# A change to a kernel

A Trainium2 kernel in Tile. Each change is traced through the code before it is run; then its result is given, and at the end why.

## The inputs

From the reference program:

~~~python
D_MODEL = 1024
BATCH = 1
SEQ = 256
DEPTH = 1
GLA_HEADS = 4
GLA_DK = 64
GLA_DV = 128
GLA_GATE_RANK = 16
GLA_GATE_TEMP = 16.0
GLA_CHUNK = 64
SWA_HEADS = 8
SWA_KV_HEADS = 2
SWA_HEAD_DIM = 64
SWA_WINDOW = 128
SWA_BLOCK = 128
PEER_HEADS = 8
PEER_N_KEYS = 128
PEER_N_EXPERTS = PEER_N_KEYS * PEER_N_KEYS
PEER_QUERY_DIM = 256
PEER_TOPK = 16
PEER_TOKEN_BLOCK = 128
RMS_EPS = 1e-6
GLA_QK_WIDTH = GLA_HEADS * GLA_DK
GLA_WIDTH = GLA_HEADS * GLA_DV
SWA_WIDTH = SWA_HEADS * SWA_HEAD_DIM
SWA_KV_WIDTH = SWA_KV_HEADS * SWA_HEAD_DIM
MIX_WIDTH = GLA_WIDTH + SWA_WIDTH
IN_WIDTH = 2 * GLA_QK_WIDTH + GLA_WIDTH + GLA_GATE_RANK + GLA_WIDTH + SWA_WIDTH + 2 * SWA_KV_WIDTH
DEPTH_2 = 2
N_HEADS = 8
HEAD_DIM = D_MODEL // N_HEADS
Q_LORA = 256
KV_LORA = 128
IDX_HEADS = 8
IDX_DIM = 64
IDX_TOPK_MAX = 256
N_KV_GROUPS = 2
HEADS_PER_GROUP = N_HEADS // N_KV_GROUPS
CMP_LEN = 32
CMP_STRIDE = 16
CMP_HID = 256
SLC_BLK = 64
N_SLC_MAX = 16
WIN = 512
D_FF = 4 * D_MODEL
Q_BLK = 128
def setup_inputs(seed=0):
    out = dict(first_inputs(seed))
    for name, value in second_inputs(seed + 1).items():
        if name != "x":
            out[name + "_2"] = value
    return out
def setup_inputs(seed=0):
    import zlib
    import numpy as np
    out = dict(_drawn_inputs(seed))
    spreads = {}
    factors = {'norm2_g': 3.291,
     'b_gla_alpha': 2.944,
     'gla_norm_g': 3.818,
     'swa_norm_g': 3.269,
     'g_attn_2': 2.708,
     'g_mlp_2': 15.709,
     'a_g_q_lat_2': 3.11,
     'a_g_kv_lat_2': 8.0,
     'a_g_k_idx_2': 3.164,
     'g_kv_shared_2': 200.0,
     'cmp_pos_k_2': 28.37,
     'g_final_2': 175.449,
     'cmp_pos_v_2': 64.0}
    for name, (base, spread) in spreads.items():
        noise = np.random.default_rng([zlib.crc32(name.encode()), seed]).standard_normal(out[name].shape)
        drawn = base * np.exp(spread * noise) if base else spread * noise
        out[name] = __import__('jax').numpy.asarray(drawn.astype(out[name].dtype))
    for name, factor in factors.items():
        out[name] = (out[name] * factor).astype(out[name].dtype)
    return out
~~~

## The kernel

This version passes the check below. Parts that the changes do not touch are left out, as marked.

~~~python
import functools
import itertools
from contextlib import ExitStack
import numpy as np
import concourse.bass as bass
import concourse.tile as tile
from concourse import mybir
F32 = mybir.dt.float32
F32R = mybir.dt.float32r
U32 = mybir.dt.uint32
AF = mybir.ActivationFunctionType
ALU = mybir.AluOpType
# ... lines 13 to 15 left out
P = 128
T = 256
D = 1024
KC = D // P
# ... lines 20 to 36 left out
class Kernel:
    def __init__(self, ctx, tc, ins):
        self.tc, self.nc, self.ins = tc, tc.nc, ins
        self.ctx = ctx
        self.cpool = ctx.enter_context(tc.tile_pool(name="consts", bufs=1))
        self.ring = ctx.enter_context(tc.tile_pool(name="ring", bufs=1))
        self.small = ctx.enter_context(tc.tile_pool(name="small", bufs=4))
        self.psum = ctx.enter_context(tc.tile_pool(name="psum", bufs=8, space=PSUM))
# ... lines 45 to 75 left out
    def weight(self, name, *idx, last=False):
        n = self.used
        assert self.order[n][:2] == (name, idx), (self.order[n], name, idx)
        self.prefetch(1 if last else 1 + self.ahead)
        if last:
# ... lines 81 to 92 left out
    def load(self, pool, src, shape, name, dtype=F32, **kw):
        t = pool.tile(shape, dtype, name=name, **kw)
        self.nc.sync.dma_start(t, src)
        return t
    def bcast_row(self, pool, src, n, name, **kw):
        return self.load(pool, bass.AP(tensor=src.tensor, offset=src.offset, ap=[[0, P], [1, n]]), [P, n], name, **kw)
    def sumsq(self, src, out, scale=1.0):
        n = src.shape[-1]
        junk = self.small.tile([P, 512], F32, name="sq_junk", tag="sq_junk", bufs=1)
        self.nc.scalar.activation(junk[:, :n], src, AF.Square, scale=scale, accum_out=out)
# ... lines 103 to 106 left out
    def rstd(self, ssq, n, cols):
        v = self.small.tile([P, 4], F32, name="rstd_v")
        self.nc.vector.tensor_scalar(v[:, :cols], ssq, 1.0 / n, EPS, op0=ALU.mult, op1=ALU.add)
        return self.power(v[:, :cols], cols)
    def x_meansq(self, x=None, eps=EPS, tts=(0, 1)):
# ... lines 112 to 120 left out
        nc.vector.tensor_scalar(v, v, 1.0 / D, eps, op0=ALU.mult, op1=ALU.add)
# ... lines 122 to 137 left out
    def scaled_split(self, p, gain, out, k):
        nc = self.nc
        hi, lo = out
        for kk in range(2):
            c = gain[:, kk:kk + 1]
            nc.scalar.activation(hi[:, k + kk], p[:, kk], AF.Copy, scale=c)
            nc.vector.scalar_tensor_tensor(lo[:, k + kk], p[:, kk], c, hi[:, k + kk].bitcast(F32),
                                           op0=ALU.mult, op1=ALU.subtract)
    def modulated_T(self, pool, steps, gs, shift, out, natural):
        nc = self.nc
        hi, lo = out
        xr = pool.tile([P, 2, D], F32, name="x_normed")
        ps = []
        def meansq(tt):
            ms = self.x_meansq(tts=(tt,))
            return self.power(ms, 1)
        def norm(tt, r):
            if tt == 0:
                nc.vector.tensor_scalar(xr[:, tt], self.x[:, tt], r, None, op0=ALU.mult)
            else:
                nc.vector.tensor_scalar(xr[:, tt, :512], self.x[:, tt, :512], r, None, op0=ALU.mult)
                nc.scalar.activation(xr[:, tt, 512:], self.x[:, tt, 512:], AF.Copy, scale=r)
            for k in range(KC):
                if tt == 0 and k % 2 == 0:
                    ps.append(self.ps().rearrange("p (k t) -> p k t", k=2))
                nc.tensor.transpose(ps[k // 2][:, k % 2, tt * P:(tt + 1) * P], xr[:, tt, k * P:(k + 1) * P], self.ident)
        low = []
        for tt, h in steps:
            if (tt, h) == (1, 0):
                r = meansq(0)
                self.prefetch(1, low)
            elif (tt, h) == (1, 1):
                norm(0, r)
        norm(1, meansq(1))
        low.pop()()
        full = {}
        for k in range(0, KC + 2, 2):
            if k < KC:
                f = full[k] = pool.tile([P, 2, T], F32, name="h_full", tag="h_full", bufs=4)
                p, g, s = ps[k // 2], gs[:, k:k + 2], shift[:, k:k + 2]
                nc.scalar.activation(f[:, 0], p[:, 0], AF.Identity, scale=g[:, 0:1], bias=s[:, 0:1])
                nc.vector.tensor_scalar(f[:, 1], p[:, 1], g[:, 1:2], s[:, 1:2], op0=ALU.mult, op1=ALU.add)
            if k:
                self.split(full[k - 2], hi[:, k - 2:k], lo[:, k - 2:k])
        def back():
            for tt, h in itertools.product(range(2), range(2)):
                p = self.ps()
                for k in range(4):
                    f = full[4 * h + k - k % 2][:, k % 2]
                    nc.tensor.transpose(p[:, k * P:(k + 1) * P], f[:, tt * P:(tt + 1) * P], self.ident)
                (nc.vector.tensor_copy if h else nc.scalar.copy)(natural[:, tt, h * 512:(h + 1) * 512], p)
        return back
# ... lines 190 to 202 left out
    def stationary_steps(self, name, tiles, hT, evac):
        tiles = [j if isinstance(j, tuple) else (j,) for j in tiles]
        for j0 in range(0, len(tiles), 2):
            js = tiles[j0:j0 + 2]
            p = self.ps().rearrange("p (j t) -> p j t", j=2)
            for i, j in enumerate(js):
                hi, lo = self.weight(name, *j)
                for k in range(KC):
                    s = slice(k * P, (k + 1) * P)
                    self.mm3(p[:, i], (hi[:, s], lo[:, s]), (hT[0][:, k], hT[1][:, k]), k == 0, k == KC - 1)
# ... lines 213 to 216 left out
    def stationary(self, name, tiles, hT, evac, fill=lambda: None):
        for _ in self.stationary_steps(name, tiles, hT, evac):
            fill()
    def moving_steps(self, name, chunks, hT, evac, calm=None):
        p = [[self.ps() for _ in range(2)] for _ in range(2)]
        for n, c in enumerate(chunks):
            idx = c if isinstance(c, tuple) else (c,)
            w = self.weight(name, *idx, last=n >= len(chunks) - (calm or self.calm))
            last = self.moving_step(p, (hT[0][:, idx[-1]], hT[1][:, idx[-1]]), n, len(chunks), w)
            if n < len(chunks) - 1:
                yield
            for tt, h in last:
                evac(tt, h, p[tt][h])
                yield tt, h
    def moving(self, name, chunks, hT, evac):
        for _ in self.moving_steps(name, chunks, hT, evac):
            pass
    def moving_step(self, p, x, k, n, w):
# ... lines 235 to 239 left out
        def products(tt, h, kk, a, b):
            x, w = parts[kk]
            self.nc.tensor.matmul(p[tt][h], x[a][:, tt * P:(tt + 1) * P], w[b][:, h * 512:(h + 1) * 512],
                                  start=(kk == 0 and a == 0 and b == 0), stop=(kk == n - 1 and a == 1))
        if k < n - 1:
            for tt, (a, b), h in itertools.product(range(2), passes, range(2)):
                products(tt, h, k, a, b)
            return ()
        def banks():
            for tt, h in itertools.product(range(2), range(2)):
                for kk, (a, b) in itertools.product((k - 1, k), passes):
                    products(tt, h, kk, a, b)
                yield tt, h
        return banks()
    def add_to_x(self, tt, h, p, scale=None):
        s = slice(h * 512, (h + 1) * 512)
        if scale is None:
            self.nc.vector.tensor_add(self.x[:, tt, s], self.x[:, tt, s], p)
        else:
            self.nc.vector.scalar_tensor_tensor(self.x[:, tt, s], p, scale[:, tt:tt + 1], self.x[:, tt, s],
                                                op0=ALU.mult, op1=ALU.add)
    def col_to_row(self, col, n):
        p = self.ps()
        for k in range(n // P):
            self.nc.tensor.transpose(p[:, k * P:(k + 1) * P], col[:, k:k + 1].to_broadcast([P, P]), self.ident)
        return p[:, :n]
    def gated_add(self, pool, out, x, p, gate):
        t = pool.tile([P, 512], F32, name="gated", tag="gated", bufs=2)
        self.nc.vector.tensor_mul(t, p, gate)
        self.nc.vector.tensor_add(out, x, t)
    def ada_dot(self, pool, j, bufs):
        nc = self.nc
        w = pool.tile([P, D], F32, name="w_ada", tag="w_ada", bufs=bufs)
        nc.sync.dma_start(w, self.ins["w_ada"][j])
# ... lines 274 to 279 stand in the diff
                for i in range(2):
# ... lines 281 to 293 stand in the diff
        nc.sync.dma_start(self.ident, ins["c_ident"])
        for tt in range(2):
            nc.sync.dma_start(self.x[:, tt], ins["x"][tt])
        nc.sync.dma_start(b_ada, ins["b_ada"])
        nc.sync.dma_start(g12, ins["norm_g"])
        nc.sync.dma_start(self.wal, ins["w_gla_alpha"])
        bal = ins["b_gla_alpha"]
        nc.sync.dma_start(self.bal, bass.AP(tensor=bal.tensor, offset=bal.offset, ap=[[0, P], [1, T]]))
        b1 = tmp.tile([P, KC], F32, name="b_scale")
        nc.vector.tensor_scalar(b1, b_ada[:, KC:2 * KC], 1.0, None, op0=ALU.add)
        r = self.power(self.x_meansq(), 2)
        diag = tmp.tile([P, 2, P], F32, name="diag_r")
        for tt in range(2):
            nc.vector.tensor_scalar(diag[:, tt], self.ident, r[:, tt:tt + 1], None, op0=ALU.mult)
        out = [self.ps().rearrange("p (j t) -> p j t", j=2) for _ in range(4)]
        px = [self.ps().rearrange("p (k t) -> p k t", k=2) for _ in range(KC // 2)]
        def columns(k):
            self.ada_dot(tmp, KC + k, 8)
            self.ada_dot(tmp, k, 8)
            gs, shift = self.mod[:, KC + k:KC + k + 1], self.mod[:, k:k + 1]
            nc.vector.scalar_tensor_tensor(gs, gs, b1[:, k:k + 1], g12[:, 0, k:k + 1], op0=ALU.add, op1=ALU.mult)
            nc.vector.tensor_add(shift, shift, b_ada[:, k:k + 1])
            for tt in range(2):
                nc.tensor.matmul(px[k // 2][:, k % 2, tt * P:(tt + 1) * P], self.x[:, tt, k * P:(k + 1) * P], diag[:, tt],
                                 start=True, stop=True)
        full = [tmp.tile([P, 2, T], F32, name=f"h_full{i}") for i in range(KC // 2)]
        def products(k):
            f = full[k // 2][:, k % 2]
            nc.scalar.activation(f, px[k // 2][:, k % 2], AF.Identity, scale=self.mod[:, KC + k:KC + k + 1],
                                 bias=self.mod[:, k:k + 1])
            w = self.whole_weight("w_in_a", k)
            for j in range(8):
                nc.tensor.matmul(out[j // 2][:, j % 2], w[:, j * P:(j + 1) * P], f, start=(k == 0 and j % 2 == 0),
                                 stop=(k == KC - 1 and j % 2 == 1))
            if k % 2:
                self.split(full[k // 2], hT[0][:, k - 1:k + 1], hT[1][:, k - 1:k + 1])
        columns(0)
        for k in range(KC):
            if k < KC - 1:
                columns(k + 1)
            products(k)
        self.prefetch(2)
        return out
    def mod_col(self, s):
        return self.mod[:, s * KC:(s + 1) * KC]
    def scale_gain(self, s, gain):
        m = self.mod_col(s)
        self.nc.vector.scalar_tensor_tensor(m, m, 1.0, gain, op0=ALU.add, op1=ALU.mult)
        return m
    def gate_row(self, pool, s, name):
        row = pool.tile([P, D], F32, name=name)
        for h in range(2):
# ... lines 346 to 355 stand in the diff
            nc.scalar.activation(self.cact, self.cact, AF.Silu)
            self.mod = self.cpool.tile([P, 48], F32, name="mod")
            self.b_ada = self.cpool.tile([P, 48], F32, name="b_ada")
            hT = self.pair(hpool, "hT")
            g12 = pool.tile([P, 2, KC], F32, name="norm_g")
            self.wal = pool.tile([16, T], F32, name="wal")
            self.bal = pool.tile([P, T], F32, name="bal")
            with tc.tile_pool(name="mod_h", bufs=1, side="right", reuse_waits="tile") as tmp:
                first = self.first_products(tmp, g12, hT)
            qT = pool.tile([P, 2, T], F32, name="gq")
            kT = pool.tile([P, 2, T], F32, name="gk")
            sqT = pool.tile([P, 4, T], F32, name="sq")
            skT = pool.tile([P, T], F32, name="sk")
            svT = pool.tile([P, T], F32, name="svT")
            alr = pool.tile([16, T], F32, name="alr")
            v = pool.tile([P, 2, 512], F32, name="gv")
            r = pool.tile([P, 2, 512], F32, name="gr")
            y = pool.tile([P, 2, D], F32, name="ycat")
            def evac(js, p):
                for i, j in enumerate(js):
                    q = p[:, i]
                    if j == 0:
                        nc.vector.tensor_copy(alr, q[:16])
                    elif j < 3:
                        nc.scalar.activation(qT[:, j - 1], q, AF.Copy, scale=0.125)
                    elif j < 5:
                        nc.vector.tensor_copy(kT[:, j - 3], q)
                    elif j == 5:
                        nc.scalar.copy(skT, q)
                    elif j == 6:
                        nc.scalar.copy(svT, q)
                    else:
                        nc.scalar.activation(sqT[:, j - 7], q, AF.Copy, scale=0.125)
            def evac_m(tt, h, p):
                if h == 0:
                    nc.vector.tensor_copy(v[:, tt], p)
                else:
# ... lines 393 to 430 stand in the diff
            with tc.manual_schedule(engines={mybir.EngineType.DVE, mybir.EngineType.Activation}):
                for n in range(7):
# ... lines 433 to 446 stand in the diff
    def gla_log_decay(self, gp, alr, dot):
        nc = self.nc
        wal, bal = self.wal, self.bal
        a = gp.tile([P, 2, T], F32, name="log_a", bufs=1)
        z = gp.tile([P, 2, T], F32, name="z", bufs=1)
        e = gp.tile([P, 2, T], F32, name="ez", bufs=1)
        p = self.ps().rearrange("p (t c) -> p t c", t=2)
        for tt in range(2):
            nc.tensor.matmul(p[:, tt], alr[:, tt * P:(tt + 1) * P], wal, start=True, stop=True)
        with self.tc.manual_schedule(engines={mybir.EngineType.DVE}):
            nc.vector.tensor_add(z, p, bal[:, None, :].to_broadcast([P, 2, T]))
            nc.vector.scalar_tensor_tensor(e, z, -1.0, z, op0=ALU.mult, op1=ALU.min)
            for k in range(2):
                dot(k)
            nc.scalar.activation(e, e, AF.Exp)
            nc.scalar.activation(e, e, AF.Ln, bias=1.0)
            nc.vector.scalar_tensor_tensor(a, z, 0.0, e, op0=ALU.min, op1=ALU.subtract)
            parts = tuple(gp.tile([P, 2, T], F32R, name=f"log_a_{s}", bufs=1) for s in ("hi", "lo"))
            return parts, self.split(a, *parts)
    def gla_scores(self, gp, a, qT, kT, fill):
        nc, ins = self.nc, self.ins
        seg = gp.tile([P, 9, P], F32R, name="seg_r", bufs=1)
        nc.scalar.copy(seg, self.load(gp, ins["c_seg"], [P, 9, P], "seg", bufs=1))
        mask = self.load(gp, ins["c_gmask"], [P, 8, P], "gmask", bufs=1)
        S = [gp.tile([P, 2, 2, P], F32, name=f"gS{h}", bufs=1) for h in range(2)]
        S01 = [gp.tile([P, 2, P], F32, name=f"gSx{h}", bufs=1) for h in range(2)]
        for h in range(2):
            nc.gpsimd.memset(S[h], 0.0)
        def scores(h, ks, qs, pairs):
            ps = self.ps().rearrange("p (c i t) -> p c i t", c=2, i=2)
            rr = slice(h * 64, h * 64 + 64)
            for n, (c, c2) in enumerate(pairs):
                for i in range(2):
# ... lines 480 to 488 left out
        def decays(lv):
# ... lines 490 to 496 left out
            ex = gp.tile([P, 2, 2, T], F32, name="gex", bufs=1)
# ... lines 498 to 500 left out
        def decayed(lv):
# ... lines 502 to 504 left out
            Y = gp.tile([P, 2, T], F32, name="gY")
# ... lines 506 to 523 left out
    def gla_out(self, gp, S, S01, v, r, y):
        nc, ins = self.nc, self.ins
        gn = self.bcast_row(gp, ins["gla_norm_g"], 512, "gla_g", bufs=1)
        for tt in range(2):
            nc.vector.tensor_mul(r[:, tt], r[:, tt], gn)
        for tt in range(2):
# ... lines 530 to 539 left out
            for h in range(4):
                s = slice(h * P, (h + 1) * P)
                nc.vector.scalar_tensor_tensor(y[:, tt, s], po[:, h], rs[:, h:h + 1], r[:, tt, s],
                                               op0=ALU.mult, op1=ALU.mult)
    def swa_steps(self, sp, sqT, skT, svT, y):
        nc, ins = self.nc, self.ins
        dist = self.load(sp, ins["c_swa"], [P, T], "swa_dist")
# ... lines 547 to 549 left out
        for h in range(8):
            nc.scalar.activation(alibi[:, h], dist, AF.Copy, scale=2.0 ** -(h + 1))
# ... lines 552 to 557 left out
        def scores(b):
# ... lines 559 to 573 left out
            nc.vector.tensor_scalar(nm, mx, -1.0, None, op0=ALU.mult)
# ... lines 575 to 578 left out
            for h in range(8):
                nc.scalar.activation(sc[:, h], sc[:, h], AF.Exp, bias=nm[:, h:h + 1], accum_out=den[:, h:h + 1])
# ... lines 581 to 590 left out
        def values(b):
# ... lines 592 to 598 left out
            nc.vector.tensor_tensor(out=o, in0=po, in1=dens[b][:, :, None].to_broadcast([P, 8, 64]), op=ALU.mult)
# ... lines 600 to 603 left out
            nc.vector.scalar_tensor_tensor(y[:, b, 512:], of, rs[:, 0:1], gn, op0=ALU.mult, op1=ALU.mult)
# ... lines 605 to 607 left out
    def experts(self, pool, gpool, hT, h_nat):
        nc, ins, tc = self.nc, self.ins, self.tc
# ... lines 610 to 617 left out
        def outputs(tt, first, last, uvs, w):
            if first:
                po[tt] = [self.ps() for _ in range(2)]
            for i, uv in enumerate(uvs):
                d = pool.tile([P, P], F32, name="diag_w", tag="diag_w", bufs=4)
                nc.scalar.activation(d, self.ident, AF.Copy, scale=w[:, i:i + 1])
                for h in range(2):
                    nc.tensor.matmul(po[tt][h], d, uv[:, D + h * 512:D + (h + 1) * 512], start=first and i == 0,
                                     stop=last and i == len(uvs) - 1)
        with tc.manual_schedule(engines={mybir.EngineType.DVE, mybir.EngineType.Activation, mybir.EngineType.Pool}):
            queries, route = self.route(pool, hT)
            groups = [(tt, h) for tt in range(2) for h in range(8)]
            routes = {0: route(*groups[0])}
            late = self.late_modulation(junk)
            halves = []
            for k in range(KC // 2):
                t = pool.tile([P, 2 * D], F32, name="uv", tag="uv", bufs=EXPERT_TILES)
                for i in range(2):
                    nc.sync.dma_start(t[:, i * D:(i + 1) * D], ins["w_ada"][5 * KC + 2 * k + i])
# ... lines 637 to 639 left out
            for w in halves[:2]:
                next(late)(w)
# ... lines 642 to 649 left out
            for w in halves[2:]:
                next(late)(w)
            for n in range(len(groups)):
# ... lines 653 to 658 left out
                w = pool.tile([P, SLOTS], F32, name="expert_w", bufs=3)
                mine = uvs.pop(n)
                starts = [0, 4, 8, 10, 12, 14, 15] if n == len(groups) - 1 else [0, 4, 8, 12]
                batches = [slice(i, j) for i, j in zip(starts, starts[1:] + [SLOTS])]
                weighed = 0
                def weigh(c):
                    nc.vector.tensor_tensor(out=w[:, c], in0=act[:, c], in1=state["gate"][:, c], op=ALU.mult)
                    outputs(tt, n % 8 == 0 and c.start == 0, n % 8 == 7 and c.stop == SLOTS, mine[c], w[:, c])
                for s in range(SLOTS):
                    if n == 0:
                        next(queries, None)
                    if more:
                        next(routes[n + 1][1], None)
                        if s >= 4:
                            next(routes[n + 1][1], None)
                    nc.vector.scalar_tensor_tensor(junk, mine[s][:, :D], 1.0, h_nat[:, tt], op0=ALU.mult, op1=ALU.mult,
                                                   accum_out=a[:, s:s + 1])
                    c = next((c for c in batches if c.stop == s + 1), None)
                    if c is not None:
                        nc.scalar.activation(act[:, c], a[:, c], AF.Gelu)
                    c = batches[weighed]
                    if c.stop + min(2, c.stop - c.start) == s + 1:
                        weigh(c)
                        weighed += 1
                    if s == (0 if n == 0 else ROUTED) and more:
                        for _ in routes[n + 1][1]:
                            pass
                        uvs[n + 1] = [gather(routes[n + 1][0]["idx"], s) for s in range(SLOTS)]
                for c in batches[weighed:]:
                    weigh(c)
            m = self.mod_col(5)
            nc.vector.tensor_add(m, m, self.b_ada[:, 5 * KC:])
            gate2 = self.gate_row(gpool, 5, "gate2")
# ... lines 692 to 698 stand in the diff
        def top16(src, vals, idx):
            nc.vector.max(out=vals[:, :8], in_=src)
            yield
            nc.vector.max_index(out=idx[:, :8], in_max=vals[:, :8], in_values=src)
            nc.vector.match_replace(out=src, in_to_replace=vals[:, :8], in_values=src, imm_value=-3e38)
            yield
            nc.vector.max(out=vals[:, 8:], in_=src)
            nc.vector.max_index(out=idx[:, 8:], in_max=vals[:, 8:], in_values=src)
            yield
        waiting = []
        def queries(js, p):
            q = rp.tile([P, 2, T], F32, name="pq", bufs=2)
            nc.scalar.copy(q, p)
            waiting.append((js, q))
        def scores(js, q):
            for i, n in enumerate(js):
                ps = self.ps().rearrange("p (t n) -> p t n", t=4)
                for tt in range(2):
                    nc.tensor.matmul(ps[:, tt], q[:, i, tt * P:(tt + 1) * P], keys[:, n % 2], start=True, stop=True)
                nc.scalar.copy(s_all[:, :, n], ps[:, :2])
        def head_steps():
            for n, _ in enumerate(self.stationary_steps("w_peer_q", range(16), hT, queries)):
                if waiting and (n == 1 or n % 2 == 0):
                    scores(*waiting.pop())
                yield
            scores(*waiting.pop())
            yield
        def group(tt, h):
            state = {}
            def steps():
                new = lambda name, shape, dt=F32: rp.tile([P] + shape, dt, name=name, bufs=3)
                top, topi = new("top_v", [2, 16]), new("top_i", [2, 16], U32)
                for side in range(2):
                    yield from top16(s_all[:, tt, 2 * h + side], top[:, side], topi[:, side])
                cand = new("cand", [16, 16])
                nc.vector.tensor_tensor(out=cand, in0=top[:, 0, :, None].to_broadcast([P, 16, 16]),
                                        in1=top[:, 1, None, :].to_broadcast([P, 16, 16]), op=ALU.add)
                yield
                best, besti = new("best_v", [16]), new("best_i", [16], U32)
                yield from top16(cand.rearrange("p a b -> p (a b)"), best, besti)
                neg, den, gate = new("gate_neg", [1]), new("gate_den", [1]), new("gate", [16])
                nc.vector.tensor_scalar(neg, best[:, :1], -1.0, None, op0=ALU.mult)
                nc.scalar.activation(gate, best, AF.Exp, bias=neg, accum_out=den)
                rank, rankf, topf = new("rank", [2, 16], U32), new("rank_f", [2, 16]), new("top_f", [2, 16])
                nc.vector.tensor_scalar(rank[:, 0], besti, 4, None, op0=ALU.logical_shift_right)
                nc.vector.tensor_scalar(rank[:, 1], besti, 15, None, op0=ALU.bitwise_and)
                nc.vector.tensor_copy(rankf, rank)
                nc.vector.tensor_copy(topf, topi)
                yield
                oh = rp.tile([P, 2, 16, 16], F32, name="lookup", bufs=2)
                bc = lambda t: t.to_broadcast([P, 2, 16, 16])
                nc.vector.tensor_tensor(out=oh, in0=bc(rankf[:, :, :, None]), in1=bc(iota[:, None, None, :]),
                                        op=ALU.is_equal)
                yield
                nc.vector.tensor_tensor(out=oh, in0=oh, in1=bc(topf[:, :, None, :]), op=ALU.mult)
                yield
                key, idx = new("key", [2, 16]), new("idx", [16], U32)
                nc.vector.tensor_reduce(key, oh, axis=AX.X, op=ALU.add)
                nc.vector.scalar_tensor_tensor(idx, key[:, 0], float(P), key[:, 1], op0=ALU.mult, op1=ALU.add)
                yield
                nc.vector.reciprocal(den, den)
                nc.vector.tensor_scalar(gate, gate, den, None, op0=ALU.mult)
                state.update(idx=idx, gate=gate)
                yield
            return state, steps()
        return head_steps(), group
    def run(self, out):
        nc, ins, tc = self.nc, self.ins, self.tc
        pool = lambda name, **kw: tc.tile_pool(name=name, bufs=1, reuse_waits="tile", **kw)
        with ExitStack() as late:
# ... lines 769 to 777 stand in the diff
            x_old = [self.x[:, tt, h * 512:(h + 1) * 512] for tt in range(2) for h in range(2)]
            xpool = self.ctx.enter_context(pool("x2"))
            self.x = xpool.tile([P, 2, D], F32, name="x_res")
            self.gains = self.load(xpool, ins["gains"], [P, 4, KC], "gains")
            self.distance_bias(xpool)
        self.latent_attention(xpool, (x_old, po, gate2), late)
        self.ahead, self.calm = 5, 2
        self.mlp(xpool, 0, 0)
        self.sparse_attention(xpool)
        self.mlp(xpool, 1, 3, out)
    def bias_rows(self, pool, dpool):
        nc, ins = self.nc, self.ins
        self.bias_dram = dpool.tile([8, P, 384], F32, name="bias_dram")
        rb = pool.tile([33, 8], F32, name="rel_bias")
        nc.gpsimd.memset(rb[32:33], NEG)
        nc.sync.dma_start(rb[:32], ins["rel_bias"])
        oh = self.load(pool, ins["c_bucket"], [33, 384], "bucket")
        rep = pool.tile([33, 8, 16], F32, name="rel_bias16")
        nc.vector.tensor_copy(rep, rb[:, :, None].to_broadcast([33, 8, 16]))
        p = self.ps()
        nc.tensor.matmul(p[:, :384], rep.rearrange("p h r -> p (h r)"), oh, start=True, stop=True)
        row = pool.tile([P, 384], F32, name="bias_row")
        nc.scalar.copy(row, p[:, :384])
        nc.sync.dma_start(self.bias_dram.rearrange("h (r c) j -> (h r) c j", c=8),
                          row[:, None, :].to_broadcast([P, 8, 384]))
    def distance_bias(self, pool):
        self.bias = pool.tile([P, 8, T], F32, name="bias")
        d = self.bias_dram
        self.nc.sync.dma_start(self.bias, bass.AP(tensor=d.tensor, offset=d.offset + P - 1,
                                                  ap=[[383, P], [P * 384, 8], [1, T]]))
    def softmax_rows(self, L, mx, weight=None, floor=None):
        nc = self.nc
        n = L.shape[1]
        if floor is None:
            nc.vector.tensor_scalar(mx, mx, -1.0, None, op0=ALU.mult)
        else:
            nc.vector.tensor_scalar(mx, mx, floor, -1.0, op0=ALU.max, op1=ALU.mult)
        den = self.small.tile([P, 4], F32, name="sm_den", bufs=8)[:, :n]
        for i in range(n):
            nc.scalar.activation(L[:, i], L[:, i], AF.Exp, bias=mx[:, i:i + 1], accum_out=den[:, i:i + 1])
# ... lines 818 to 822 left out
        for i in range(n):
            last = nc.vector.tensor_scalar(L[:, i], L[:, i], den[:, i:i + 1], None, op0=ALU.mult)
        return last
    def add_max(self, out, in0, in1, mx):
        self.nc.vector.tensor_tensor_reduce(out=out, in0=in0, in1=in1, scale=1.0, scalar=-3e38, op0=ALU.add, op1=ALU.max,
                                            accum_out=mx)
# ... lines 829 to 841 left out
    def latents(self, pool, pr, g, eps, rx, lat, latT, widx, absorbed):
# ... lines 843 to 855 left out
        def squares(parts):
            ms = self.small.tile([P, len(parts), 2], F32, name="lat_ms", bufs=2)
            for i, (s0, n) in enumerate(parts):
                self.sumsq(raw[:, 0, s0:s0 + n], ms[:, i, 0:1], n ** -0.5)
                q = raw[:, 1, s0:s0 + n]
                nc.vector.scalar_tensor_tensor(junk[:, :n], q, 1.0 / n, q, op0=ALU.mult, op1=ALU.mult,
                                               accum_out=ms[:, i, 1:2])
# ... lines 863 to 867 left out
        def normed(r, s0, n, to):
            for tt in range(2):
                nc.vector.scalar_tensor_tensor(lat[:, tt, to:to + n], raw[:, tt, s0:s0 + n], r[:, tt:tt + 1],
                                               g[:, s0:s0 + n], op0=ALU.mult, op1=ALU.mult)
# ... lines 872 to 884 left out
        for to in (384, 448):
            normed(r[:, 2:], 384, 64, to)
        normed(r, 256, 128, 256)
        last = transposed((3, 2), nc.vector.tensor_copy)
        nc.scalar.copy(*copies[2])
        nc.scalar.copy(*copies[3])
        for tt in range(2):
            nc.vector.tensor_scalar(widx[:, tt], raw[:, tt, 448:456], rx[:, tt:tt + 1], 8.0 ** -0.5 * 64.0 ** -0.5,
                                    op0=ALU.mult, op1=ALU.mult)
        return first, last
    def block_end(self, pool, parts, late, hT, products):
# ... lines 896 to 903 left out
        for n, (tt, h, s) in enumerate(banks):
# ... lines 905 to 907 left out
            nc.gpsimd.tensor_tensor(out=xg[:, tt, s], in0=xp[:, tt, s], in1=fg[:, s], op=ALU.mult)
            for k in range(4 * h, 4 * h + 4):
                nc.tensor.transpose(ps[k // 2][:, k % 2, tt * P:(tt + 1) * P], xp[:, tt, k * P:(k + 1) * P], self.ident)
        late.close()
        for n, (tt, h, s) in enumerate(banks):
            self.scaled_split(ps[n], self.end_gain[:, 0, 2 * n:2 * n + 2], hT, 2 * n)
# ... lines 914 to 925 left out
    def latent_attention(self, xpool, parts, late):
        nc, ins, tc = self.nc, self.ins, self.tc
        early = ExitStack()
        with tc.tile_pool(name="latents", bufs=1, reuse_waits="tile") as lpool, ExitStack() as rest:
            pool = early.enter_context(tc.tile_pool(name="block_end", bufs=1, reuse_waits="tile"))
            hT = self.pair(xpool, "hT")
            g = self.bcast_row(lpool, ins["a_gains"], 448, "lat_g")
            wqi = self.load(lpool, ins["a_w_q_idx"], [P, 2, 512], "wqi")
            wuq = self.load(lpool, ins["a_w_uq"], [P, 8, T], "wuq")
            wuk = self.load(lpool, ins["a_w_uk"], [P, 8, P], "wuk")
            pr = []
            def products(k2):
                if not pr:
                    pr.extend(self.ps() for _ in range(2))
                hi, lo = self.weight("a_w_in", k2, last=k2 > 2)
                for kk in range(2):
                    k = 2 * k2 + kk
                    s = slice(kk * 456, (kk + 1) * 456)
                    for tt in range(2):
                        t = slice(tt * P, (tt + 1) * P)
                        self.mm3(pr[tt][:, :456], (hT[0][:, k, t], hT[1][:, k, t]), (hi[:, s], lo[:, s]),
# ... lines 947 to 951 left out
            with tc.manual_schedule(engines={mybir.EngineType.DVE, mybir.EngineType.Activation}):
                self.ahead = 1
                rn, var = self.block_end(pool, parts, late, hT, products)
# ... lines 955 to 957 left out
                nc.vector.tensor_scalar(eps, var, EPS, None, op0=ALU.mult)
                ready = self.latents(pool, pr, g, eps, rx, lat, latT, widx, (wuq, wuk, w_abs))
                for tt in range(2):
                    nc.scalar.activation(self.x[:, tt], self.x[:, tt], AF.Copy, scale=rn[:, tt:tt + 1])
            early.close()
            self.big = self.ctx.enter_context(tc.tile_pool(name="big_ring", bufs=1, side="right", reuse_waits="tile"))
            pool = rest.enter_context(tc.tile_pool(name="dsa", bufs=1, reuse_waits="tile"))
            cneg = self.load(pool, ins["c_causal"], [P, T], "c_causal")
            wuv = self.load(pool, ins["a_w_uv"], [P, 8, P], "wuv")
            def proj(w, n, evac):
                for j in range(0, n, 2):
# ... lines 969 to 973 left out
                    last = evac(j, p)
                return last
# ... lines 976 to 978 left out
            for qb in (1, 0):
# ... lines 980 to 983 left out
                for h0, half in itertools.product(range(0, 8, 2 * per), range(2)):
# ... lines 985 to 992 left out
                    for i, h in enumerate(heads):
                        nc.vector.scalar_tensor_tensor(w, rl[:, i], widx[:, qb, h:h + 1], prev, op0=ALU.mult, op1=ALU.add)
# ... lines 995 to 1001 left out
            for qb in range(2):
                nc.vector.tensor_scalar(keepers[qb], keepers[qb], -2e38, NEG, op0=ALU.is_gt, op1=ALU.mult)
            qa = pool.tile([P, 8, T], F32, name="q_abs")
            projected = proj(w_abs, 8, lambda j, p: nc.scalar.activation(qa[:, j:j + 2], p, AF.Copy, scale=float(128.0 ** -0.5)))
# ... lines 1006 to 1019 left out
            oT = self.pair(xpool, "hT")
            groups = [(h0, qb) for h0 in (0, 4) for qb in (1, 0)]
            weights, weights_T, done = {}, {}, {}
            def softmax(n):
                h0, qb = groups[n]
                L = weights[n] = pool.tile([P, 4, P * (qb + 1)], F32, name="dsa_L", tag=f"dsa_L{qb}", bufs=2)
# ... lines 1026 to 1046 left out
            ops = {"S": softmax, "T": transposed, "V": values, "U": heads_out, "W": lambda n: next(steps), "P": weights_ready}
            steps = self.moving_steps("a_w_o", range(KC), oT, self.add_to_x)
            for o in "S1 T1 S0 V1 T0 S3 V0 U0 S2 P0 T3 W0 V3 T2 W1 V2 W2 U4 W3".split():
                ops[o[0]](int(o[1]))
            for _ in steps:
                pass
    def mlp(self, xpool, layer, gain, out=None):
        nc, ins, tc = self.nc, self.ins, self.tc
        with tc.tile_pool(name="mlp", bufs=1, reuse_waits="tile") as pool:
            hT = self.pair(xpool, "hT")
            self.x_T([(self.gains[:, gain], hT)])
# ... lines 1058 to 1068 left out
            self.stationary("w_up", [(layer, j) for j in range(32)], hT, evac)
            steps = self.moving_steps("w_down", [(layer, k) for k in range(32)], u,
                                      lambda tt, h, p: self.add_to_x(tt, h, p, rx2))
            if out is not None:
                self.finish(pool, steps, out)
            for _ in steps:
                pass
    def sparse_attention(self, xpool):
        nc, ins, tc = self.nc, self.ins, self.tc
        with tc.tile_pool(name="nsa", bufs=1, reuse_waits="tile") as pool:
            hkv, hq = self.pair(xpool, "hT"), self.pair(pool, "h_q")
# ... lines 1080 to 1087 left out
            w2 = self.load(pool, ins["cmp_w2"], [P, 2, 2, P], "cmp_w2")
            pos = self.load(pool, ins["cmp_pos"], [P, 2, 32], "cmp_pos")
            cm = self.load(pool, ins["c_cmp"], [P, 2, 15], "cmp_mask")
# ... lines 1091 to 1121 left out
            for tt in range(2):
                nc.scalar.activation(vs[:, tt], pv[tt], AF.Copy, scale=rx[:, tt:tt + 1])
# ... lines 1124 to 1162 left out
            oT = self.pair(xpool, "hT")
            def scores(n):
# ... lines 1165 to 1167 left out
                L = weights[n] = pool.tile([P, 4, S], F32, name="nsa_L", tag=f"nsa_L{qb}", bufs=2)
# ... lines 1169 to 1192 left out
            def cmp_scores(g):
# ... lines 1194 to 1201 left out
                L = L4.rearrange("p t h n -> p (t h) n")
# ... lines 1203 to 1211 left out
                nc.vector.tensor_tensor(out=den.rearrange("p (t h) -> p t h", t=2),
                                        in0=den.rearrange("p (t h) -> p t h", t=2), in1=gate(g, 0), op=ALU.mult)
                nc.vector.tensor_tensor(out=L, in0=L, in1=den[:, :, None].to_broadcast([P, 8, 15]), op=ALU.mult)
            def cmp_transposed(g):
                L = weights.pop(("c", g))
# ... lines 1217 to 1222 left out
            def evac_q(js, p):
                for i, j in enumerate(js):
                    if j == 0:
                        nc.vector.tensor_mul(gT, p[:24, i], rrow[:24])
                    else:
                        nc.vector.scalar_tensor_tensor(qT[:, j - 1], p[:, i], float(128.0 ** -0.5), rrow,
                                                       op0=ALU.mult, op1=ALU.mult)
# ... lines 1230 to 1234 left out
            ops = {"T": transposed, "S": scores, "V": values, "c": cmp_transposed, "C": cmp_scores,
                   "W": lambda n: next(steps)}
            steps = self.moving_steps("b_w_o", range(KC), oT, self.add_to_x)
# ... lines 1238 to 1241 left out
            for _ in steps:
# ... lines 1243 to 1245 left out
    def finish(self, pool, steps, out):
# ... lines 1247 to 1249 left out
        for tt, h in (s for s in steps if s):
# ... lines 1251 to 1260 left out
        for tt in (1, 0):
            y = self.x[:, tt]
            nc.scalar.activation(y[:, :512], xg[tt][:, :512], AF.Copy, scale=r[tt])
            nc.sync.dma_start(out[tt][:, :512], y[:, :512])
            nc.vector.tensor_scalar(y[:, 512:], xg[tt][:, 512:], r[tt], None, op0=ALU.mult)
# ... lines 1266 to 1298 left out
def _arrays(inp):
# ... lines 1300 to 1304 left out
    a["w_ada"] = g["w_ada"][0].T.reshape(48, P, D)
    a["b_ada"] = col(g["b_ada"])
# ... lines 1307 to 1319 left out
    a["keys"] = np.stack([g["peer_keys_1"][0].T, g["peer_keys_2"][0].T], axis=1)
# ... lines 1321 to 1354 left out
    ins = {k: nc.dram_tensor(f"in_{k}", v.shape, mybir.dt.from_np(v.dtype), kind="ExternalInput").ap()
           for k, v in arrays.items()}
# ... lines 1357 to 1361 left out
~~~

## The check

Each version is built for the chip and then run in the instruction-level simulator with its race detector on. The run must end, and the outputs must be finite and agree with the reference within bounds. A version can fail by a data race, a semaphore race, a deadlock, NaN or inf, wrong values, a read of memory that it has not written, or a refusal by the build. The simulator fills memory that was never written with NaN and refuses most reads of bytes that still belong to an earlier tile. Tile gives a tile its slot at its first write; tiles of one tag take their slots in the order in which the code first writes them, while other ready work may be reordered; a deadlock over slots is found when the kernel is built.

## Change 1, to the kernel above

~~~diff
--- before.py
+++ after.py
@@ -274,6 +274,12 @@
         junk = pool.tile([P, D], F32, name="ada_junk", tag="ada_junk", bufs=1)
         nc.vector.scalar_tensor_tensor(junk, w, 1.0, self.cact, op0=ALU.mult, op1=ALU.mult,
                                        accum_out=self.mod[:, j:j + 1])
+    def ada_sum(self, pool, j, bufs):
+        nc = self.nc
+        w = pool.tile([P, D], F32, name="w_ada", tag="w_ada", bufs=bufs)
+        nc.sync.dma_start(w, self.ins["w_ada"][j])
+        nc.gpsimd.tensor_tensor(out=w, in0=w, in1=self.cact, op=ALU.mult)
+        nc.scalar.activation(w, w, AF.Copy, accum_out=self.mod[:, j:j + 1])
     def late_modulation(self, junk):
         for k in range(0, KC, 2):
             def columns(w, k=k):
@@ -281,13 +287,6 @@
                     self.nc.vector.scalar_tensor_tensor(junk, w[:, i * D:(i + 1) * D], 1.0, self.cact, op0=ALU.mult,
                                                         op1=ALU.mult, accum_out=self.mod[:, 5 * KC + k + i:5 * KC + k + i + 1])
             yield columns
-    def modulation(self, pool, which, bufs=3):
-        nc = self.nc
-        for s in which:
-            for k in range(KC):
-                self.ada_dot(pool, s * KC + k, bufs)
-            m = self.mod[:, s * KC:(s + 1) * KC]
-            nc.vector.tensor_add(m, m, self.b_ada[:, s * KC:(s + 1) * KC])
     def first_products(self, tmp, g12, hT):
         nc, ins = self.nc, self.ins
         b_ada = self.b_ada
@@ -346,10 +345,11 @@
             p = self.col_to_row(self.mod_col(s)[:, 4 * h:4 * h + 4], 512)
             self.nc.scalar.copy(row[:, h * 512:(h + 1) * 512], p)
         return row
-    def mixer(self, hpool, mid, npool):
+    def mixer(self, hpool, mid, dpool, npool):
         nc, ins, tc = self.nc, self.ins, self.tc
         with tc.tile_pool(name="mix", bufs=1) as pool:
             self.x = mid.tile([P, 2, D], F32, name="x_mid")
+            self.keys = hpool.tile([P, 2, P], F32, name="keys")
             c = ins["c"]
             self.cact = hpool.tile([P, D], F32, name="c_act")
             nc.sync.dma_start(self.cact, bass.AP(tensor=c.tensor, offset=c.offset, ap=[[0, P], [1, D]]))
@@ -393,38 +393,41 @@
                     nc.scalar.activation(r[:, tt], p, AF.Silu)
             with tc.tile_pool(name="gla", bufs=2, side="right", reuse_waits="tile") as gp:
                 evac((0, 1), first[0])
-                a, last = self.gla_log_decay(gp, alr, lambda k: self.ada_dot(pool, 2 * KC + k, 3))
+                a, last = self.gla_log_decay(gp, alr, lambda k: self.ada_sum(pool, 2 * KC + k, 3))
                 for i in range(1, 4):
                     evac((2 * i, 2 * i + 1), first[i])
                 sq = self.stationary_steps("w_in_s", range(3), hT, lambda js, p: evac([8 + j for j in js], p))
                 vr = self.moving_steps("w_in_m", range(KC), hT, evac_m)
+                nc.sync.dma_start(self.keys, ins["keys"])
+                with tc.tile_pool(name="rel", bufs=1) as rpool:
+                    self.bias_rows(rpool, dpool)
                 with tc.tile_pool(name="swa", bufs=1) as sp:
                     swa = self.swa_steps(sp, sqT, skT, svT, y)
-                    dots = iter(range(2 * KC + 2, 3 * KC))
+                    dots = itertools.chain(range(2 * KC + 2, 3 * KC), range(4 * KC, 5 * KC), range(3 * KC, 4 * KC))
                     order = iter([{"q": sq, "s": swa, "v": vr}[c] for c in "qqqsvsvsvsvsvsvvvvvv"])
                     counts = iter("122222222")
                     def fill():
                         for g in itertools.islice(order, int(next(counts))):
                             next(g)
-                        for j in itertools.islice(dots, 1):
+                        for j in itertools.islice(dots, 2):
                             with tc.issue_after(last.ins):
-                                self.ada_dot(pool, j, 3)
+                                self.ada_sum(pool, j, 3)
                     fill()
                     S, S01 = self.gla_scores(gp, a, qT, kT, fill)
                     for g in order:
                         next(g)
-                    m = self.mod_col(2)
-                    nc.vector.tensor_add(m, m, self.b_ada[:, 2 * KC:3 * KC])
+                        for j in itertools.islice(dots, 2):
+                            self.ada_sum(pool, j, 3)
+                    for s in (2, 4, 3):
+                        m = self.mod_col(s)
+                        nc.vector.tensor_add(m, m, self.b_ada[:, s * KC:(s + 1) * KC])
                 yT = self.pair(hpool, "hT")
                 self.split_T(y, yT, (4, 6))
                 self.gla_out(gp, S, S01, v, r, y)
             gate1 = self.gate_row(pool, 2, "gate1")
             self.end_gain = self.load(self.cpool, ins["end_gains"], [P, 2, KC], "end_gain")
             nc.vector.tensor_mul(self.end_gain[:, 0], self.end_gain[:, 0], self.end_gain[:, 1])
-            self.modulation(pool, (4,))
             self.scale_gain(4, g12[:, 1])
-            for k in range(4):
-                self.ada_dot(pool, 3 * KC + k, 3)
             half = lambda h: slice(h * 512, (h + 1) * 512)
             steps = self.moving_steps("w_out", W_OUT_ORDER, yT, lambda tt, h, p: self.gated_add(
                 pool, self.x[:, tt, half(h)], self.x[:, tt, half(h)], p, gate1[:, half(h)]), 3)
@@ -433,14 +436,10 @@
                     next(steps)
                     if n == 3:
                         self.split_T(y, yT, (0, 2))
-                    if n < 4:
-                        self.ada_dot(pool, 3 * KC + 4 + n, 3)
-                m = self.mod_col(3)
-                nc.vector.tensor_add(m, m, self.b_ada[:, 3 * KC:4 * KC])
                 hT = self.pair(hpool, "hT")
                 h_nat = npool().tile([P, 2, D], F32, name="h_nat")
                 with tc.tile_pool(name="mod_h2", bufs=1, side="right", reuse_waits="tile") as tmp:
-                    back = self.modulated_T(tmp, steps, self.mod_col(4), m, hT, h_nat)
+                    back = self.modulated_T(tmp, steps, self.mod_col(4), self.mod_col(3), hT, h_nat)
                     self.prefetch(2)
                     back()
         return hT, h_nat
@@ -692,7 +691,7 @@
         return [po[0], po[1]], gate2
     def route(self, rp, hT):
         nc, ins = self.nc, self.ins
-        keys = self.load(rp, ins["keys"], [P, 2, P], "keys")
+        keys = self.keys
         iota = rp.tile([P, 16], F32, name="iota16")
         nc.gpsimd.iota(iota, pattern=[[1, 16]], base=0, channel_multiplier=0, allow_small_or_imprecise_dtypes=True)
         s_all = rp.tile([P, 2, 16, P], F32, name="key_scores")
@@ -769,9 +768,7 @@
             dpool = self.ctx.enter_context(pool("dram", space=DRAM))
             mid = late.enter_context(pool("x_mid", side="right"))
             with pool("h") as hpool:
-                hT, h_nat = self.mixer(hpool, mid, lambda: late.enter_context(pool("h_natural", side="right")))
-                with pool("rel") as rpool:
-                    self.bias_rows(rpool, dpool)
+                hT, h_nat = self.mixer(hpool, mid, dpool, lambda: late.enter_context(pool("h_natural", side="right")))
                 gpool = late.enter_context(pool("gates", side="right"))
                 with pool("experts") as epool:
                     po, gate2 = self.experts(epool, gpool, hT, h_nat)
~~~

### Trace

1. Hunks in order.
 - `ada_sum`: new helper on tag `w_ada`; DMA, a Pool multiply in place, a ScalarE Copy with `accum_out` into one column of `self.mod`.
 - `modulation`: removed.
 - `mixer` signature gains `dpool`; `self.keys` is `hpool.tile([P, 2, P])`, 1024 bytes per partition.
 - In the `gla` block, `dot` becomes `ada_sum`; the keys DMA and `bias_rows` (pool `rel`, one PSUM bank, `bias_dram`) move in; `dots` becomes a chain of three ranges; two dots go with each fill and each later step; biases are added for sections 2, 4 and 3.
 - After the block, `modulation(pool, (4,))` and the eight dots of section 3 go; `modulated_T` takes `self.mod_col(3)`.
 - `route` reads `self.keys`; `run` drops its `rel` pool.

2. Operands of `ada_sum`. `nc.gpsimd.tensor_tensor(out=w, in0=w, in1=self.cact, op=ALU.mult)` has three F32 operands in SBUF, each [128, 1024]. The Trainium skill bars Pool from PSUM, and no PSUM is touched. `cact` is loaded by DMA and passed through Silu before `first_products`, which already reads it. The ScalarE instruction reads and writes `w` at the same addresses with step 1 and writes one column. The kernel uses `accum_out` the same way for Square and Exp, into fresh tiles; the skill describes the accumulator output as the sum of the fp32 results along the free dimension, whichever function is evaluated. Copy with scale 1 therefore gives the sum of w·c, which is what `ada_dot` gave on DVE. All legal.

3. Does Pool's result reach ScalarE in order? The DMA, the Pool write and the ScalarE read all name the tile `w`, so Tile generates RAW semaphores for each. The fourth `w_ada` tile reuses the slot of the first of three; its DMA waits on a release that depends on all accessors, the ScalarE instruction among them. Each tile is consumed without needing a later one of that tag, so no cycle over three slots appears.

4. Are all columns computed? KC is 8. `gla_log_decay` runs `dot(0)` and `dot(1)`: columns 16 and 17. The chain holds 18..23, 32..39, 24..31: 6 + 8 + 8 = 22. The order string has 3 q, 6 s and 11 v, 20 entries. With M calls of `fill` (M at most 9, the length of `counts`), 2M − 1 entries and 2M dots go; 21 − 2M entries remain and offer 42 − 4M more. The total offered is 42 − 2M; at M = 9 it is 24, and it is larger for smaller M. 24 covers 22, so the chain is emptied. First fill takes columns 18 and 19; the second 20 and 21; the third 22 and 23; the fourth 32 and 33; the last pair is 30 and 31. Although lines of `gla_scores` that call `fill` are partly left out, the bound holds for every permitted M.

5. Which readers come after? The loop `for s in (2, 4, 3)` stands after `for g in order`, hence after every dot in trace order. Each add reads columns 8s..8s+7 and `b_ada`, loaded by `nc.sync.dma_start(b_ada, ins["b_ada"])`. `scale_gain(4, g12[:, 1])` then forms (m + 1)·gain with the bias inside m, as before. `gate_row(pool, 2, ...)` reads section 2 after its bias. Section 3 gets its bias once; the removed add after the `n` loop does not leave a second one. Sections 0 and 1 remain in `first_products`, and 5 in `late_modulation`. ScalarE column writes and DVE adds overlap in bytes only where Tile has an edge. Values agree.

6. Does `issue_after(last.ins)` misbehave? The edge goes to instructions on `last`'s engine. `last` comes from `split`, whose body is left out. If it is DVE, the block has no DVE instruction and no edge arises; if it is ScalarE, the edge points backward in trace order. Neither direction closes a cycle.

7. Manual order. In `gla_log_decay` only DVE is manual. Its list there loses two dots and keeps z, e and a with their waits. ScalarE's Exp and Ln are free to fall on either side of the Copy instructions, which do not touch e. In the later block that fixes DVE and Activation, `range(7)` now has only `next(steps)` and `split_T`; the waits removed with it were those of the dots and of their bias, whose results already exist.

8. `bias_rows` in its new place. `bias_dram` comes from `dpool`, entered on `self.ctx` before `mixer`, and lives until `distance_bias` reads it. `rb[:32]` is written by DMA and `rb[32:33]` by Pool memset before `rep` reads all 33 rows. `oh` is loaded, and `row` is copied from the bank's 384 written columns. Nothing is read unwritten.

9. Could its PSUM bank wait for ever? By then `first[0]` to `first[3]` have their evacuations in the trace, the log-decay bank is read by `tensor_add(z, p, ...)`, and `sq` and `vr` are generators not yet started, so hold no bank. The bias bank is freed by `nc.scalar.copy(row, p[:, :384])`, which needs only its own matmul. Every earlier holder has its release ahead.

10. `rel` closes before `swa` opens on the same left side, so the two can share addresses. The store from `row` is an accessor, and `swa`'s first writes wait for its release. That store depends on nothing in `swa`. The SP queue could block if a waiting load were put ahead of it, but the scheduler orders SP itself and the store can always be ready first; no printed line forces the reverse.

11. Keys. `self.keys` is written by its own DMA from `ins["keys"]`, and `hpool` stays open around `experts`, so the matmuls in `route` read [128, 128] halves of live, written bytes. No later tile of `hpool` carries the name `keys` in the printed lines.

12. Space. The `mix` pool loses `ada_junk`, 4096 bytes, since its only users there were `ada_dot` calls; `h` gains 1024. `rel` holds about 3.6 KB before padding where `swa` later puts its `alibi`, one [P, 8, T] tile worth 8 KB if its shape follows the loop over `alibi[:, h]`. Net pressure in the mixer falls; in `experts` the keys merely move pool.

13. Removed names. `modulation` had one printed caller, and that line is removed. `mixer`'s sole printed call passes `dpool` in the new position.

14. Weighing. No fault was found. The riskiest new access is the in-place Pool write to `w` followed by the ScalarE read, closed by Tile's tracking of the one tile; next is the reuse of `rel`'s bytes by `swa`, closed by the pool release. The remaining doubt lies in slot scheduling and unseen lines. The forecast is a pass.

Verdict before the run: it passes the check (chance of passing: 86 in 100).

### Result

The version passed the check. It also gave the right result on a Trainium2 chip.

## Why change 1 passed

A near version read memory that it had not written, or went out of bounds:

~~~text
RuntimeError: Attempt to read data for sbuf tensor mod_86 (id: 11) accessed memory that's partially uninitialized
~~~

From that version to this one:

~~~diff
--- before.py
+++ after.py
@@ -417,5 +417,5 @@
                     for g in order:
                         next(g)
-                        for j in itertools.islice(dots, 1):
+                        for j in itertools.islice(dots, 2):
                             self.ada_sum(pool, j, 3)
                     for s in (2, 4, 3):
~~~

The change could most easily break by leaving a column of `self.mod` unwritten. The columns of sections 3 and 4, and six of section 2, now come from one iterator, `dots`, of 6 + 8 + 8 = 22 columns, and nothing drains what is left of it. The old dots of section 3, under `for k in range(4):` and `if n < 4:`, and the `modulation` call for section 4 are gone, so `dots` is the only source of these columns.

The order string has 20 entries. M calls of `fill` take 2M − 1 of them and 2M dots, which leaves 21 − 2M entries for `for g in order:`. With `itertools.islice(dots, 2)` there, 2M + 2(21 − 2M) = 42 − 2M dots are offered. `counts` has nine entries, so M is at most 9 and at least 24 are offered.

The near version has `itertools.islice(dots, 1)` on that line: 2M + 21 − 2M = 21 dots, whatever M is. The one left over is the last of `range(3 * KC, 4 * KC)`, column 31. The add for section 3 then reads columns 24 to 31. The message names `mod_86` as "partially uninitialized"; it does not name the column or the reader, so that add is the likely one.

The rule comes from the message and the stated check: most reads of memory never written are refused, the one in the message among them. The count comes from the code.

The trace in hindsight. The forecast was right. Step 4 decided it: 42 − 2M offered, 24 at M = 9, against 22 needed, with 30 and 31 as the last pair; all recount correctly. Step 14 named the Pool write before the ScalarE read as riskiest, while the near version fell at the count of step 4.

Step 2 is false in "for Square and Exp, into fresh tiles": the Exp lines `nc.scalar.activation(sc[:, h], sc[:, h], AF.Exp, ...` and `nc.scalar.activation(L[:, i], L[:, i], AF.Exp, ...` work in place, and `sq_junk` is one reused buffer.

Step 6 rests on the left-out body of `split`, step 12's `alibi` size on a left-out shape, and step 10's "can always be ready first" on a guess. The pass settles the doubts about slots and space for this build.

To carry over. When separate loops over the columns of a tile are merged into one iterator drawn a few at a time inside another loop, count what every draw offers against the iterator's length before the first read of the whole range.
